# A change to a kernel

A Trainium2 kernel in raw Bass. Each change is traced through the code before it is run; then its result is given, and at the end why.

## The inputs

From the reference program:

~~~python
D_MODEL = 1024
BATCH = 1
SEQ = 256
DEPTH = 2
HEAD_DIM = 64
N_MIXERS = 2
DSW_GROUPS = ((128, 1), (512, 4), (2048, 16))
DSW_N_GROUPS = len(DSW_GROUPS)
DSW_HEADS_PER_GROUP = D_MODEL // (2 * HEAD_DIM)
DSW_HEADS = DSW_N_GROUPS * DSW_HEADS_PER_GROUP
DSW_OUT_WIDTH = DSW_HEADS_PER_GROUP * HEAD_DIM
MOBA_HEADS = D_MODEL // HEAD_DIM
MOBA_BLOCK = 256
MOBA_TOPK = 3
MOBA_Q_CHUNK = 32
D_FF = 4 * D_MODEL
REL_BUCKETS = 32
REL_MAX_DISTANCE = 2048
BIAS_HEADS = max(DSW_HEADS, MOBA_HEADS)
N_A_LAYERS = (DEPTH + 1) // 2
N_B_LAYERS = DEPTH // 2
EPS = 1e-6
NEG = -1e30
SCALE = HEAD_DIM ** -0.5
CTX_LEN = 256
GRID_W = 64
ROPE_THETA = 10000.0
QBLK = 128
A_HEADS = (D_MODEL // 2) // HEAD_DIM
A_KV_HEADS = A_HEADS // 4
A_WIDTH = A_HEADS * HEAD_DIM
B_WIDTH = D_MODEL - A_WIDTH
CONV_WIDTH = 31
AB_IN = A_WIDTH + 2 * A_KV_HEADS * HEAD_DIM + 2 * B_WIDTH
C_HEADS = (D_MODEL // 2) // HEAD_DIM
C_KV_HEADS = C_HEADS // 4
C_WIDTH = C_HEADS * HEAD_DIM
WINDOW = 128
def setup_inputs(seed=0):
    out = dict(first_inputs(seed))
    for name, value in second_inputs(seed + 1).items():
        if name != "x":
            out[name + "_2"] = value
    return out
def setup_inputs(seed=0):
    import zlib
    import numpy as np
    out = dict(_drawn_inputs(seed))
    spreads = {}
    factors = {'norm_mix': 4.647,
     'norm_ffn': 3.232,
     'a_q_gain': 8.0,
     'a_k_gain': 8.0,
     'b_q_gain': 8.0,
     'b_k_gain': 8.0,
     'ctx_2': 3.723,
     'mod_b_2': 2.802,
     'ln1_g_2': 8.0,
     'ln2_g_2': 5.759,
     'q_norm_a_2': 8.0,
     'k_norm_a_2': 8.0,
     'conv_b_2': 8.0,
     'conv_ln_g_2': 8.0,
     'conv_ln_b_2': 8.0,
     'q_norm_c_2': 8.0,
     'k_norm_c_2': 22.826,
     'sink_c_2': 8.0,
     'pool_scale_2': 8.0,
     'rt_grp_b_2': 8.0,
     'rt_exp_b_2': 8.0}
    for name, (base, spread) in spreads.items():
        noise = np.random.default_rng([zlib.crc32(name.encode()), seed]).standard_normal(out[name].shape)
        drawn = base * np.exp(spread * noise) if base else spread * noise
        out[name] = jnp.asarray(drawn.astype(out[name].dtype))
    for name, factor in factors.items():
        out[name] = (out[name] * factor).astype(out[name].dtype)
    return out
~~~

## The kernel

This version passes the check below. Parts that the changes do not touch are left out, as marked.

~~~python
from contextlib import ExitStack
import numpy as np
import concourse.bass as bass
from concourse import mybir
def Record(**fields):
    return type("Record", (), fields)
F32, I32, U32 = mybir.dt.float32, mybir.dt.int32, mybir.dt.uint32
ALU, ACT, AX = mybir.AluOpType, mybir.ActivationFunctionType, mybir.AxisListType.X
P = 128
D = 1024
KD = D // P
SEQ = CTX = 256
# ... lines 13 to 16 left out
BANK = 512
# ... lines 18 to 30 left out
NE = EG * EPG
CAP = 64
# ... lines 33 to 37 left out
MID = 8
# ... lines 39 to 121 left out
    def tiles(self, n, trips=1):
# ... lines 123 to 140 left out
def build(nc, ins, out):
    ctx = ExitStack()
    with ctx:
# ... lines 144 to 151 left out
        def shared(kind, **totals):
            if kind not in kinds:
                kinds[kind] = (sems(kind, " ".join(totals)), {n: 0 for n in totals})
            sem_set, base = kinds[kind]
            before = Record(**base)
            for n, total in totals.items():
                base[n] += total
            return sem_set, before
# ... lines 160 to 171 left out
        modrow = sb("modrow", [P, BANK])
# ... lines 173 to 177 left out
        PS = ctx.enter_context(nc.psum_tensor("PS", [P, 8, BANK], F32))
# ... lines 179 to 202 left out
        rows_d = dram("rows_d", (SEQ + CTX, 4, D))
        mod_d = dram("mod_d", (2, 2, 6 * D))
        R = Ring()
# ... lines 206 to 209 left out
        for l in range(2):
            head = R.tiles(5)
            body = R.tiles(16)
            tail = R.tiles(7)
# ... lines 214 to 230 left out
        used = [sem(f"tile_used{s}") for s in range(RING)]
# ... lines 232 to 235 left out
        def tile_used(eng, tile, i=0):
            eng.wait_ge(used[tile.slot], use(tile, i) + 1)
# ... lines 238 to 270 left out
        def act_norm_sums(act, n, tiles=(0, 1)):
# ... lines 272 to 275 left out
        def act_norm_sum(act, n, t):
# ... lines 277 to 279 left out
            root(act, n.root[:, t:t + 1], n.total[:, t:t + 1], D).then_inc(n.s.root, 1)
# ... lines 281 to 298 left out
        def norm_out(eng, n, half):
            for k in range(4 * half, 4 * half + 4):
# ... lines 301 to 309 left out
                elif b is None:
                    eng.tensor_scalar(dst, src, g, None, ALU.mult).then_inc(n.s.out, 1)
                else:
                    eng.tensor_scalar(dst, src, g, b, ALU.mult, ALU.add).then_inc(n.s.out, 1)
# ... lines 314 to 399 left out
        def dve_qkv(dve, q, between=None):
            own = own_steps(dve)
            for u, w in enumerate(q.units):
# ... lines 403 to 418 left out
                if w.qk.rope is None:
                    for c in range(w.qk.dup):
                        ins = dve.tensor_tensor(dst[:, :, c, :], src, inv, ALU.mult)
# ... lines 422 to 436 left out
                for c in range(w.qk.dup):
                    ins = dve.tensor_tensor(dst[:, :, c, :], r[1], r[2], ALU.add)
# ... lines 439 to 537 left out
        def dve_pairs(dve, a, between=None):
# ... lines 539 to 555 left out
            def plain_tops(i):
# ... lines 557 to 559 left out
                dve.tensor_scalar(pair_col(3, i), pair_col(0, i), -SCALE, None, ALU.mult).then_inc(s.top, 1)
            for i in range(n + 2):
# ... lines 562 to 570 left out
                if i < n:
# ... lines 572 to 578 left out
                    for u in range(2):
                        p = a.probs(i, u)
                        dve.tensor_scalar(p, p, pair_col(2, i)[:, u:u + 1], None, ALU.mult).then_inc(s.normed, 1)
# ... lines 582 to 615 left out
        def dve_proj(dve, x, units=None):
            for u, w in enumerate(x.units):
# ... lines 618 to 622 left out
                if w.gate is not None:
                    dve.tensor_tensor(gated, src, w.gate, ALU.mult).then_inc(x.s.gated, 1)
# ... lines 625 to 636 left out
        def pe_ffn(pe, f, tail=None):
# ... lines 638 to 673 left out
            for j in range(1, FF_TILES - 3):
                first, mod_a, mod_b, second = T.body[4 * (j - 1):4 * j]
# ... lines 676 to 696 left out
        def act_ffn(act, f, tail=None):
# ... lines 698 to 711 left out
        def dve_ffn(dve, f, rows=None, tail=None):
            s, b0 = f.s, f.b
            def hidden_out(j):
                for b in range(2):
                    dve.wait_ge(s.relu, b0.relu + 2 * j + b + 1)
                    dve.tensor_tensor(hiddenT[:, j % 2, 2 * b:2 * b + 2, :].rearrange("p a b -> p (a b)"),
                                      relu[:, b, :], relu[:, b, :], ALU.mult).then_inc(s.hidden, 1)
            def mod_part(r, b, tile, i, ks):
                base = b0.mod_step + (2 * r + b) * MOD_STEPS
                for k in ks:
                    for v in range(2):
# ... lines 723 to 725 left out
                        else:
                            dve.wait_ge(s.mod_step, base + n - 1)
                            ins = dve.scalar_tensor_tensor(acc, w, silu_c[:, k, v:v + 1], acc, ALU.mult, ALU.add)
                        ins.then_inc(used[tile.slot] if n == MOD_STEPS else s.mod_step, 1)
            def mod_row(r):
# ... lines 731 to 734 left out
                dve.tensor_tensor(modrow[:, :], PS[:, 2 + r % 2, :], modbias[:, :], ALU.add).then_inc(s.mod_row, 1)
# ... lines 736 to 759 left out
        def pool_ffn(pool, f):
            s, b0 = f.s, f.b
            for r in range(MOD_N // 2):
                if r:
                    pool.wait_ge(s.mod_row, b0.mod_row + r)
                for b in range(2):
                    cols = slice((2 * r + b) * BANK, (2 * r + b + 1) * BANK)
                    pool.dma_start(modbias[64 * b:64 * b + 64, :],
                                   ins["mod_b_2"][f.l:f.l + 1, cols].to_broadcast([64, BANK])).then_inc(s.mod_bias, 16)
                pool.wait_ge(s.mod_row, b0.mod_row + r + 1)
                for b in range(2):
                    cols = slice((2 * r + b) * BANK, (2 * r + b + 1) * BANK)
                    pool.dma_start(mod_d[f.l, :, cols], modrow[64 * b:64 * b + 64:32, :]).then_inc(s.mod_out, 16)
# ... lines 773 to 859 left out
        def mid_used(eng, tile):
            if tile.slot is None:
                eng.wait_ge(tile.done, tile.done_at)
            else:
                tile_used(eng, tile)
        def pe_moe(pe, m):
# ... lines 866 to 895 left out
            def gate_up(u, gate, up, gate_done, up_done):
                xT = XgT[:, u, :].rearrange("p (k c) -> p k c", k=KD)
                gate, up = columns_of(gate), columns_of(up)
                for k in range(KD):
                    g = pe.matmul(PS[0:CAP, u, :], xT[:, k, :], gate[k], start=(k == 0), stop=(k == KD - 1))
                    if k == KD - 1:
                        g.then_inc(gate_done, 1) if gate_done is not None else None
# ... lines 903 to 910 left out
            def down(u, tile, done):
# ... lines 912 to 919 left out
            def inner(e, u, tiles, i=0):
                gate, up = tiles
# ... lines 922 to 925 left out
            def outer(e, u, dn, i=0):
                pe.wait_ge(s.hT, b0.hT + e + 1)
                pe.wait_ge(s.y_copied, b0.y_copied + e + 1)
# ... lines 929 to 949 left out
            def middle(e, M):
                for u, gate, up, dn in ((1, M.gate_a, M.up_a, M.down_a), (0, M.gate_b, M.up_b, M.down_b)):
                    pe.wait_ge(s.xT, b0.xT + e + 1)
                    mid_ready(pe, gate)
                    mid_ready(pe, up)
                    gate_up(u, gate, up, mid_done(gate), mid_done(up))
                    tokens_in(1 - u, MID + 1)
                    pe.wait_ge(s.hT, b0.hT + e)
                    pe.wait_ge(s.y_copied, b0.y_copied + e)
                    mid_ready(pe, dn)
                    down(1 - u, dn, mid_done(dn))
                    hidden_turned(e)
                    e += 1
            with pe.Fori(0, MID) as i:
                both(i, W.body)
            middle(2 * MID + 1, m.mid)
            with pe.Fori(MID + 1, NE // 2 - 1) as i:
# ... lines 967 to 971 left out
            inner(NE - 1, 1, W.tail[0:2])
            outer(NE - 2, 0, W.tail[2])
            hidden_turned(NE - 1)
            outer(NE - 1, 1, W.tail[3])
            o = m.o
            with pe.If(extra > 0):
                with pe.Fori(0, extra) as i:
                    gate, up, dn = m.T.over
                    pe.wait_ge(o.gathered, (i + 1) * 16)
                    turn_x(0, o.step)
                    pe.wait_ge(o.step, i * STEPS + X_OUT)
                    pe.wait_ge(o.full, (i + 1) * 32)
                    gate_up(0, gate, up, None, o.step)
                    pe.wait_ge(o.step, i * STEPS + HIDDEN)
                    turn_h(o.step)
                    pe.wait_ge(o.step, i * STEPS + H_OUT)
                    pe.wait_ge(o.down_full, (i + 1) * 16)
                    down(0, dn, o.down)
                    pe.wait_ge(o.step, i * STEPS + Y_COPIED)
        def combine_order(T):
            return (2, 3, 0, 1)[4 - T:] if T == 4 else (0, 1)
        def act_moe(act, m):
# ... lines 994 to 1001 left out
            act.wait_ge(s.group_top, b0.group_top + 1)
            for t in range(T):
                act.activation(m.gexp[:, t, :], m.logits[:, t, 0:EG], ACT.Exp, bias=m.ngtop[:, t:t + 1],
# ... lines 1005 to 1011 stand in the diff
            spare_load(act, m, "gate_b", 1)
            def x_out(u, done):
                act.copy(XgT[:, u, :], PS[:, 4 + u, :]).then_inc(done, 1)
            def swish_gate(u, done):
                act.activation(swish[CAP:P, :], PS[0:CAP, u, :], ACT.Silu).then_inc(done, 1)
            def y_out(u, done):
                act.copy(Yo[:, u, :], PS[:, 2 + u, :]).then_inc(done, 1)
            def gate_out(u, gate, i=0):
# ... lines 1020 to 1025 stand in the diff
                y_out(u, s.y_copied)
            W, last = m.T, NE // 2 - 1
            gate_out(0, W.head[0])
            gate_out(1, W.body[0])
            rows_out(0, W.body[2], first=True)
            gate_out(0, W.body[3])
            rows_out(1, W.body[5], first=True)
            def both(i, B):
                gate_out(1, B[0], i)
                rows_out(0, B[2], i)
                gate_out(0, B[3], i)
                rows_out(1, B[5], i)
            def middle(M):
# ... lines 1039 to 1047 stand in the diff
            with act.Fori(MID + 1, last) as i:
                both(i, W.rest)
# ... lines 1050 to 1056 stand in the diff
            o = m.o
            with act.If(extra > 0):
                with act.Fori(0, extra) as i:
                    act.wait_ge(o.step, i * STEPS + X_TURNED)
# ... lines 1061 to 1069 stand in the diff
            act.wait_ge(s.weights_ready, b0.weights_ready + 1)
            for n, t in enumerate(combine_order(T)):
                act.wait_ge(s.fetched[n], (b0.fetched0, b0.fetched2)[n // 2] + 16)
                act.activation(fetched[:, n, 0, :], fetched[:, n, 0, :], ACT.Copy, scale=m.wts[:, 0, t:t + 1])\
                   .then_inc(s.weighted, 1)
        def dve_moe(dve, m, first=None, after=None):
            s, b0, T, n = m.s, m.b, m.tiles, 2 * m.tiles
            step = own_steps(dve)
            def do(ins):
                step(ins)
                step.wait()
            def over(a, shape, *axes):
                for x in axes:
                    a = a.unsqueeze(x)
                return a.to_broadcast(shape)
            def flat(a):
                return a.rearrange("p a b -> p (a b)")
            dve.memset(Xg[0:CAP], 0.0).then_inc(s.cleared, 1)
            do(dve.memset(m.picked[:, T, :], 0.0))
            dve.wait_ge(s.logits, b0.logits + T // 2)
            dve.wait_ge(s.weights, b0.weights + 64)
            do(dve.tensor_tensor(m.logits, PS[:, 4, 0:T * (EG + NE)].rearrange("p (t e) -> p t e", t=T),
                                 over(m.rb, [P, T, EG + NE], 1), ALU.add))
            groups, shape = m.logits[:, :, 0:EG], [P, T, EG]
            do(dve.tensor_reduce(m.gtop, groups, AX, ALU.max))
            do(dve.tensor_tensor(m.gmark, groups, over(m.gtop, shape, 2), ALU.is_equal))
            do(dve.tensor_tensor(m.gmark, m.gmark, over(C("first"), shape, 1), ALU.mult))
            do(dve.tensor_reduce(m.gsel, m.gmark, AX, ALU.max))
            shape = [P, T, NE]
            do(dve.tensor_tensor(m.masked, over(C("group"), shape, 1), over(m.gsel, shape, 2), ALU.not_equal))
            do(dve.scalar_tensor_tensor(m.masked, m.masked, NEG, m.logits[:, :, EG:], ALU.mult, ALU.add))
            for t in range(T):
                do(dve.max(m.etop[:, t, :], m.masked[:, t, :]))
                do(dve.max_index(m.eidx[:, t, :], m.etop[:, t, :], m.masked[:, t, :]))
            do(dve.tensor_copy(m.esel, m.eidx[:, :, 0:2].rearrange("p t j -> p j t")))
            hot = m.hot.rearrange("p j t e -> p (j t) e")
            do(dve.tensor_tensor(hot, over(C("expert"), [P, n, NE], 1), over(flat(m.esel), [P, n, NE], 2),
                                 ALU.is_equal))
            dve.tensor_tensor(m.picked[:, 0:T, :], m.hot[:, 0], m.hot[:, 1], ALU.add).then_inc(s.picked, 1)
            dve.tensor_scalar(m.ngtop, m.gtop, -1.0, None, ALU.mult).then_inc(s.group_top, 1)
            dve.tensor_tensor(m.gap, m.etop[:, :, 1], m.etop[:, :, 0], ALU.subtract).then_inc(s.expert_gap, 1)
            code = [C("token")[:, 4 * j:4 * j + T] for j in range(2)]
            for j in range(2):
                do(dve.tensor_tensor(m.hot_token[:, j], m.hot[:, j], over(code[j], shape, 2), ALU.mult))
            dve.wait_ge(s.rank, b0.rank + 1)
            rank = PS[:, 5, 0:T * NE].rearrange("p (t e) -> p t e", t=T)
            for j in range(2):
                do(dve.tensor_tensor(m.tmp[:, j], m.hot[:, j], rank, ALU.mult))
            tmp, pos, turn = m.tmp.rearrange("p j t e -> p (j t) e"), flat(m.pos), flat(m.turn_no)
            do(dve.tensor_reduce(pos, tmp, AX, ALU.add))
            dve.tensor_tensor(m.slot_hot, over(C("slot"), [P, n, CAP], 1), over(pos, [P, n, CAP], 2),
                              ALU.is_equal).then_inc(s.placed, 1)
            full = T * P // CAP - 1
            do(dve.tensor_copy(m.count, PS[:, 5, T * NE:(T + 1) * NE]))
            do(dve.tensor_tensor(m.more[:, :, 0:full], over(m.count, [P, NE, full], 2),
                                 over(C("full")[:, 0:full], [P, NE, full], 1), ALU.is_gt))
            do(dve.tensor_reduce(m.extra, m.more[:, :, 0:full], AX, ALU.add))
            def rows_of(first, last, idx_done, row_done):
                dve.wait_ge(s.ids, b0.ids + 1 + 2 * (first > 0))
                idx_done(dve.tensor_scalar(m.idx[0:CAP, first:last], PS[0:CAP, 7, first:last], -0.25, PLACES / 4,
                                           ALU.mult, ALU.add))
                dve.wait_ge(s.ids, b0.ids + 2 + 2 * (first > 0))
                row_done(dve.tensor_scalar(m.row[:, first:last], PS[:, 7, first:last], -2.0, C("half"),
                                           ALU.mult, ALU.add))
            rows_of(0, NE, lambda ins: ins.then_inc(s.routed, 1), lambda ins: ins.then_inc(s.row_known, 1))
            def place_overflow():
                x = m.extra
                for i in range(5):
                    y, d = m.scan[i % 2], 1 << i
                    dve.tensor_copy(y[:, 0:d], x[:, 0:d])
                    do(dve.tensor_tensor(y[:, d:], x[:, d:], x[:, 0:NE - d], ALU.add))
                    x = y
                through = x
                do(dve.tensor_tensor(m.before, through, m.extra, ALU.subtract))
                start, blk, slot = flat(m.start), flat(m.blk), flat(m.slot)
                do(dve.tensor_tensor(tmp, hot, over(m.before, [P, n, NE], 1), ALU.mult))
                do(dve.tensor_reduce(start, tmp, AX, ALU.add))
                marks = m.more.rearrange("p a b -> p (a b)")[:, 0:n * full].rearrange("p (a b) -> p a b", b=full)
                do(dve.tensor_tensor(marks, over(pos, [P, n, full], 2), over(C("full")[:, 0:full], [P, n, full], 1),
                                     ALU.is_ge))
                do(dve.tensor_reduce(turn, marks, AX, ALU.add))
                do(dve.tensor_scalar(blk, turn, 0.0, -float(PLACES), ALU.is_equal, ALU.mult))
                do(dve.tensor_tensor(blk, blk, turn, ALU.add))
                do(dve.scalar_tensor_tensor(blk, start, -1.0, blk, ALU.add, ALU.add))
                do(dve.scalar_tensor_tensor(slot, turn, -float(CAP), pos, ALU.mult, ALU.add))
                do(dve.tensor_tensor(m.over_hot, over(C("block"), [P, n, OVER], 1), over(blk, [P, n, OVER], 2),
                                     ALU.is_equal))
                for j in range(2):
                    part = m.over_hot[:, j * T:(j + 1) * T, :]
                    do(dve.tensor_tensor(part, part, over(code[j], [P, T, OVER], 2), ALU.mult))
                dve.tensor_tensor(m.slot_hot, over(C("slot"), [P, n, CAP], 1), over(slot, [P, n, CAP], 2),
                                  ALU.is_equal).then_inc(s.placed, 1)
                r = slice(0, 1)
                do(dve.tensor_tensor(m.full_before[r], over(through[r], [1, OVER, NE], 1),
                                     C("over")[r].rearrange("p (b e) -> p b e", b=OVER), ALU.is_le))
                do(dve.tensor_reduce(m.regsf[r, 0:OVER], m.full_before[r], AX, ALU.add))
                do(dve.tensor_scalar(m.regsf[r, 0:OVER], m.regsf[r, 0:OVER], float(NE - 1), None, ALU.min))
                do(dve.tensor_copy(m.regsf[r, OVER:OVER + 1], through[r, NE - 1:NE]))
                dve.tensor_copy(m.regs[r], m.regsf[r]).then_inc(s.routed, 1)
            def weights():
                dve.wait_ge(s.expert_exp, b0.expert_exp + 1)
                dve.wait_ge(s.group_exp, b0.group_exp + T)
                do(dve.scalar_tensor_tensor(m.den, m.ratio, 1.0, m.gsum, ALU.add, ALU.mult))
                do(dve.reciprocal(m.wts[:, 0, :], m.den))
                do(dve.tensor_tensor(m.wts[:, 1, :], m.wts[:, 0, :], m.ratio, ALU.mult))
                dve.sem_inc(s.weights_ready, 1)
            def hidden(u, done):
                dve.tensor_tensor(hid[CAP:P, :], PS[CAP:P, u, :], swish[CAP:P, :], ALU.mult).then_inc(done, 1)
            def h_out(done):
                dve.tensor_copy(hidT.rearrange("p a b -> p (a b)"), PS[:, 6, 0:4 * CAP]).then_inc(done, 1)
            def tokens_out(e, u):
                dve.wait_ge(s.x_turned, b0.x_turned + e + 1)
                dve.tensor_copy(XgT[:, u, :], PS[:, 4 + u, :]).then_inc(s.xT, 1)
            def hidden_out(e, u, up, i=0):
                dve.wait_ge(s.swish, b0.swish + e + 1)
                tile_used(dve, up, i)
# ... lines 1186 to 1191 stand in the diff
            hidden_out(0, 0, m.T.head[1])
            weights()
# ... lines 1194 to 1210 stand in the diff
            with dve.Fori(MID + 1, NE // 2 - 1) as i:
                both(i, m.T.rest)
            rows_of(NE, NB, lambda ins: ins.then_inc(s.routed, 1), lambda ins: ins.then_inc(s.row_known, 1))
# ... lines 1214 to 1219 stand in the diff
                    dve.wait_ge(o.step, i * STEPS + SWISH)
                    dve.wait_ge(o.step, i * STEPS + GATE_UP)
# ... lines 1222 to 1236 stand in the diff
        def router_loads(pool, m):
            pool.dma_start(m.rw[:, :, 0:EG], ins["rt_grp_w_2"][m.l].rearrange("(k p) e -> p k e", p=P))\
                .then_inc(m.s.weights, 16)
            pool.dma_start(m.rw[:, :, EG:], ins["rt_exp_w_2"][m.l].rearrange("(k p) e -> p k e", p=P))\
                .then_inc(m.s.weights, 16)
            pool.dma_start(m.rb[:, 0:EG], ins["rt_grp_b_2"][m.l:m.l + 1, :].to_broadcast([P, EG]))\
                .then_inc(m.s.weights, 16)
            pool.dma_start(m.rb[:, EG:], ins["rt_exp_b_2"][m.l:m.l + 1, :].to_broadcast([P, NE]))\
                .then_inc(m.s.weights, 16)
        def pool_moe(pool, m, beside=None, gates_in=None):
# ... lines 1247 to 1250 left out
            def gather(u, blk, done):
                pool.indirect_dma_start(out=Xg[0:CAP, u, :], out_offset=None, in_=tokens_d,
                                        in_offset=bass.IndirectOffsetOnAxis(ap=m.idx[0:CAP, blk:blk + 1], axis=0),
                                        bounds_check=SEQ + CTX - 1, oob_is_err=False).then_inc(done, 16)
            def scatter(u, blk, done):
                pool.indirect_dma_start(out=half_rows,
                                        out_offset=bass.IndirectOffsetOnAxis(ap=m.row[:, blk:blk + 1], axis=0),
                                        in_=Yo[:, u, :], in_offset=None,
                                        bounds_check=8 * (SEQ + CTX) - 1, oob_is_err=False).then_inc(done, 16)
            half_rows = rows_d.rearrange("t j (h c) -> (t j h) c", h=2)
            pool.wait_ge(s.cleared, b0.cleared + 1)
            for e in range(NE + 4):
                if e < NE:
# ... lines 1264 to 1269 stand in the diff
                    pool.wait_ge(s.routed, b0.routed + 3)
                    extra = pool.value_load(m.regs[0:1, OVER:OVER + 1], min_val=0, max_val=m.over)
                    pool.wait_ge(s.x_turned, b0.x_turned + NE - 1)
                    with pool.If(extra > 0):
                        gather(0, NE, m.o.gathered)
                if e >= 4:
                    if e == 4:
# ... lines 1277 to 1283 stand in the diff
            pool.wait_ge(s.row_known, b0.row_known + 2)
            o = m.o
            def overflow_rows(i):
                with pool.If(extra > i):
                    if i:
                        gather(0, NE + i, o.gathered)
                    pool.wait_ge(o.step, i * STEPS + Y_COPIED)
                    scatter(0, NE + i, o.y_stored)
                    pool.wait_ge(o.y_stored, (i + 1) * 16)
                    if i + 1 < m.over:
                        overflow_rows(i + 1)
            overflow_rows(0)
            for u in range(2):
                pool.wait_ge(s.y_stored[u], b0.y_stored0 + NE // 2 * 16)
            pool.sem_inc(s.stored, 1)
# ... lines 1299 to 1304 stand in the diff
        kT2 = area(12288, 2, SEQ + CTX)
        v2 = area(13312, 4, P)
        W2 = 15872
        rope_bufs = dict(normed=area(W2, 3, BANK), squares=area(W2 + 1536, 2, BANK),
# ... lines 1309 to 1313 left out
        gates = area(10240, 2, D)
# ... lines 1315 to 1318 left out
            return modT[:, c:c + KD]
        def gain_of(l, j, which):
            c = ((l * 2 + j) * 2 + which) * KD
            return modg[:, c:c + KD]
# ... lines 1323 to 1329 stand in the diff
        L = second[0]
        L.nc = norm_stage(cx, XT[:, :, SEQ:SEQ + CTX], gain_of(0, 1, 0), shift_of(0, 1, 0),
                          [(s_cx, 16)] + mod_ready)
        L.nx = norm_stage(hx, XT[:, :, 0:SEQ], gain_of(0, 0, 0), shift_of(0, 0, 0), f_b.done + mod_ready)
# ... lines 1334 to 1345 left out
        L.qc = qkv_stage(XT, attention_units(Tq, Tk, (2, 3), (2, 3), "q_norm_a_2", "k_norm_a_2"), hold=True, **rope_bufs)
        L.q = qkv_stage(XT, attention_units(Tq, Tk, (0, 1), (0, 1), "q_norm_a_2", "k_norm_a_2"), **rope_bufs)
        def grouped_steps(tiles, out, keys_of, bias_of=None):
            steps = []
            for p in range(4):
                kv = p // 2
                for t in range(tiles):
                    k0, k1 = keys_of(t)
                    halves = [slice(u * HD, (u + 1) * HD) for u in range(2)]
                    steps.append(Record(
                        pair=p, width=k1 - k0, out=out[:, p, t * P:(t + 1) * P],
                        scores=[(u, 0, qT2[h, p, t * P:(t + 1) * P], kT2[h, kv, k0:k1]) for u, h in enumerate(halves)],
# ... lines 1358 to 1378 left out
        DIAGS = 2 * D // P
# ... lines 1380 to 1382 left out
        L.at = second_attention(grouped_steps(4, ot_ab, lambda t: (0, 512) if t < 2 else (SEQ, SEQ + CTX)),
                                L.qc.done + L.q.done + glu_done, 6, biased=False)
# ... lines 1385 to 1389 left out
        L.pr = proj_stage(lambda k: ot_ab[:, k, :] if k < 4 else MT[:, k, :], out_units(T_abo, (2, 3), (0, 1)),
                          L.at.done, temp=area(12288, 2, BANK))
        L.nc2 = norm_stage(cx, XT[:, :, SEQ:SEQ + CTX], gain_of(0, 1, 1), shift_of(0, 1, 1),
                           [(L.pr.s.added, L.pr.b.added + 4)])
        L.nx2 = norm_stage(hx, XT[:, :, 0:SEQ], gain_of(0, 0, 1), shift_of(0, 0, 1), L.pr.done)
        L = second[1]
        L.nc = norm_stage(cx, XT[:, :, SEQ:SEQ + CTX], gain_of(1, 1, 0), shift_of(1, 1, 0), [])
        L.nx = norm_stage(hx, XT[:, :, 0:SEQ], gain_of(1, 0, 0), shift_of(1, 0, 0), [], bank=4, col=8,
                          spare=area(12544, D))
# ... lines 1399 to 1401 left out
        L.q = qkv_stage(XT, units, **rope_bufs)
# ... lines 1403 to 1411 left out
        L.at = second_attention(
            grouped_steps(2, MT1, lambda t: (0, 512), lambda t: band[:, t:t + 1, :]),
            L.q.done + [(s_band.loaded, 16), (s_nsinks, 1)], 7,
            sinks=lambda p, u, sign: sinks[:, (1 - sign) // 2, 2 * p:2 * p + 2][:, u if isinstance(u, slice) else slice(u, u + 1)])
        L.pr = proj_stage(lambda k: MT1[:, k, :], out_units(T_cdo, (0, 1)), L.at.done + [(s_pool.out, 4)])
        L.nx2 = norm_stage(hx, XT[:, :, 0:SEQ], gain_of(1, 0, 1), shift_of(1, 0, 1), L.pr.done)
        Xg = area(4096, 2, D)
# ... lines 1419 to 1421 left out
        hidT = area(12288, 4, CAP)
        Yo = area(12544, 2, BANK)
        token_rows = area(6144, 2, D)
# ... lines 1425 to 1427 left out
        spare_pieces = (
            dict(down_a=[(area(0, 4, D), 0)],
                 gate_b=[(modacc[:, :, :], 0), (xn[:, :, :].rearrange("p a (b c) -> p (a b) c", c=BANK), 4)],
                 up_b=[(eighths(16576, 4), 0), (eighths(10240, 4), 4)]),
            dict(gate_a=[(eighths(8192, 4), 0), (eighths(15616, 4), 4)],
                 down_a=[(area(0, 4, D), 0)],
                 gate_b=[(modacc[:, :, :], 0), (xn[:, :, :].rearrange("p a (b c) -> p (a b) c", c=BANK), 4)],
                 up_b=[(eighths(17664, 3), 0), (modbias[:, :].rearrange("p (a b) -> p a b", a=1), 3),
                       (eighths(10240, 4), 4)]))
        def moe_stage(l, tiles, T):
            m = Record(l=l, tiles=tiles, T=T, over=blocks_most(tiles * P) - NE)
            m.blocks = NE + m.over
            T2, E = tiles // 2 * 16, NE // 2 * 16
            m.s, m.b = shared("moe", token_turned=tiles, token_copied=tiles, token_stored0=T2, token_stored1=T2,
                              weights=64, logits=tiles // 2, group_top=1, group_exp=tiles, expert_gap=1, expert_exp=1,
                              picked=1, rank=1, placed=2, ids=4, routed=3, row_known=2, cleared=1, gathered0=E, gathered1=E,
# ... lines 1444 to 1450 stand in the diff
            all_loaded = m.b.spare_loaded + 16 * sum(len(pieces) for pieces in spare_pieces[l].values())
            m.spare = {}
            for n, part in enumerate([p for p in ("gate_a", "down_a", "gate_b", "up_b") if p in spare_pieces[l]]):
                pieces = spare_pieces[l][part]
                columns = [piece[:, k, :] for piece, _ in pieces for k in range(piece.shape[1])]
                m.spare[part] = Record(slot=None, pieces=pieces, columns=columns, rows=pieces[0][0],
                                       loaded=m.s.spare_loaded, loaded_at=all_loaded,
                                       done=m.s.spare_used, done_at=m.b.spare_used + n + 1)
            m.mid = Record(**{**T.mid, **m.spare})
            m.s.gathered, m.s.y_stored = (m.s.gathered0, m.s.gathered1), (m.s.y_stored0, m.s.y_stored1)
            m.s.fetched = (m.s.fetched0, m.s.fetched1, m.s.fetched2, m.s.fetched3)
            m.s.token_stored = (m.s.token_stored0, m.s.token_stored1)
            n, col = 2 * tiles, [RT]
            def take(*shape, dt=None):
# ... lines 1465 to 1467 left out
                return a if dt is None else a.bitcast(dt)
            m.rw = modrow[:, 0:KD * (EG + NE)].rearrange("p (k e) -> p k e", k=KD)
            m.rb = modrow[:, KD * (EG + NE):(KD + 1) * (EG + NE)]
# ... lines 1471 to 1482 left out
            m.slot_hot, m.over_hot = take(n, CAP), take(n, OVER)
# ... lines 1484 to 1488 left out
        moes = [moe_stage(0, 4, T_moe[0]),
                moe_stage(1, 2, T_moe[1])]
        second[1].nc.ready = [(moes[0].s.combined, moes[0].b.combined + 2), (s_mod.copied, 2), (s_mod.gain, 8)]
        second[1].nx.ready = moes[0].done
        fetched = area(0, 4, 2, D)
# ... lines 1494 to 1534 left out
        def _(sp):
            def load(tile, src, i=0):
                assert tile.first or isinstance(i, int)
                if tile.first:
                    sp.wait_ge(used[tile.slot], use(tile, i))
# ... lines 1540 to 1545 left out
            def ffn_loads(l, T):
                w1, w2, mw = ins["ffn_w1"][l], ins["ffn_w2"][l], ins["mod_w_2"][l]
                def rows(j):
# ... lines 1549 to 1563 left out
            sp.dma_start(hx[:, :, :], ins["x"][0].rearrange("(t p) d -> p t d", p=P)).then_inc(s_x, 16)
            sp.dma_start(const[:, :], ins["shape_table"]).then_inc(s_const, 16)
            load(T_aqkv[0], columns(ins["a_w_qkv"][0], 0))
            sp.wait_ge(s_diag, 32)
# ... lines 1568 to 1583 left out
            def moe_loads(m):
# ... lines 1585 to 1606 left out
                sp.wait_ge(m.s.routed, m.b.routed + 2)
                extra = sp.value_load(m.regs[0:1, OVER:OVER + 1], min_val=0, max_val=m.over)
                def overflow_loads(i):
                    with sp.If(extra > i):
                        e = sp.value_load(m.regs[0:1, i:i + 1], min_val=0, max_val=NE - 1)
                        for n, (t, (name, k)) in enumerate(zip(m.T.over, names)):
                            sp.wait_ge(used[t.slot], t.times)
# ... lines 1614 to 1616 left out
                        sp.wait_ge(m.o.full, 32 * (i + 1))
                        sp.wait_ge(m.o.down_full, 16 * (i + 1))
                        sp.wait_ge(m.o.down, i + 1)
# ... lines 1620 to 1631 left out
            for n, t in enumerate(combine_order(2)):
                sp.wait_ge(moes[1].s.combined, moes[1].b.combined + n + 1)
                sp.dma_start(out[0][t * P:(t + 1) * P, :], hx[:, t, :]).then_inc(s_out, 16)
            sp.wait_ge(s_out, 32)
        @block.tensor
        def _(pe):
# ... lines 1638 to 1654 left out
            def turn_mod(l, bank):
                pe.wait_ge(s_mod.rows, 16 * (l + 1))
# ... lines 1657 to 1775 left out
        def _(act):
# ... lines 1777 to 1862 left out
            act.wait_ge(moes[0].s.combined, moes[0].b.combined + 3)
# ... lines 1864 to 1885 left out
        def _(dve):
# ... lines 1887 to 1925 left out
            def rope_tables(L):
                dve.wait_ge(L.s.rope_loaded, L.b.rope_loaded + 48)
                for v in range(2):
                    gain = rope_gain[:, v, :]
                    tab = rope_tab[:, v, 0, :].rearrange("p (t d) -> p t d", t=2)
                    dve.tensor_tensor(tab, rope_src[:, 0, :].rearrange("p (t d) -> p t d", t=2),
                                      gain.unsqueeze(1).to_broadcast([P, 2, HD]), ALU.mult).then_inc(L.s.rope_ready, 1)
                    tab = rope_tab[:, v, 1, :].rearrange("p (t d) -> p t d", t=2)
                    src = rope_src[:, 1, :].rearrange("p (t d) -> p t d", t=2)
                    for a, b in ((0, HD // 2), (HD // 2, 0)):
                        dve.tensor_tensor(tab[:, :, a:a + HD // 2], src[:, :, a:a + HD // 2],
                                          gain[:, b:b + HD // 2].unsqueeze(1).to_broadcast([P, 2, HD // 2]),
                                          ALU.mult).then_inc(L.s.rope_ready, 1)
# ... lines 1939 to 1947 left out
            def gated(stream, c):
# ... lines 1949 to 1951 left out
                dve.tensor_tensor(glu[:, c, stream, TAPS // 2:TAPS // 2 + SEQ], PS[:, 4 + 2 * (c % 2), 0:SEQ],
                                  sig[:, c % 2, 0:SEQ], ALU.mult).then_inc(s_glu.out, 1)
# ... lines 1954 to 1971 left out
            dve.wait_ge(L0.s.rope_ready, L0.b.rope_ready + 6)
# ... lines 1973 to 1996 left out
            dve.wait_ge(L0.s.gate1, L0.b.gate1 + 32)
# ... lines 1998 to 2012 left out
            dve.wait_ge(L1.s.rope_ready, L1.b.rope_ready + 6)
# ... lines 2014 to 2016 left out
            dve.tensor_scalar(sinks[:, 1, :], sinks[:, 0, :], -1.0, None, ALU.mult).then_inc(s_nsinks, 1)
            dve.wait_ge(s_nsinks, 1)
            dve_pairs(dve, L1.at)
            dve.wait_ge(L1.s.gate1, L1.b.gate1 + 16)
# ... lines 2021 to 2025 left out
        def _(pool):
# ... lines 2027 to 2050 left out
            def mod_rows(l):
                pool.dma_start(modrows[0:96, l, :], mod_d[l].rearrange("j (r c) -> (j r) c", c=P))\
                    .then_inc(s_mod.rows, 16)
# ... lines 2054 to 2061 left out
            L0, L1 = second
            def rope_loads(L, q_name, k_name):
                pool.dma_start(rope_src.rearrange("p a b -> p (a b)"), ins["shape_rope"]).then_inc(L.s.rope_loaded, 16)
                for v, name in enumerate((q_name, k_name)):
                    pool.dma_start(rope_gain[:, v, :], ins[name][0:1, :].to_broadcast([P, HD]))\
                        .then_inc(L.s.rope_loaded, 16)
            def gate_loads(L, which, streams, sem):
                c = slice((3 * which + 2) * D, (3 * which + 3) * D)
                for j in range(streams):
                    pool.dma_start(gates[:, j, :], mod_d[L.l, j:j + 1, c].to_broadcast([P, D])).then_inc(sem, 16)
# ... lines 2072 to 2077 left out
            router_loads(pool, moes[0])
# ... lines 2079 to 2085 left out
            gate_loads(L0, 0, 2, L0.s.gate1)
            def next_layer():
                router_loads(pool, moes[1])
                rope_loads(L1, "q_norm_c_2", "k_norm_c_2")
            pool_moe(pool, moes[0], beside=next_layer, gates_in=lambda: gate_loads(L0, 1, 2, L0.s.gate2))
            at(pool, *moes[0].done)
            pool.dma_start(band.rearrange("p a b -> p (a b)"), ins["shape_window"].rearrange("p a b -> p (a b)"))\
                .then_inc(s_band.loaded, 16)
            pool.dma_start(pool_w, ins["pool_w_2"][0].rearrange("g c d -> c g d")).then_inc(s_band.weights, 16)
            pool.dma_start(sinks[:, 0, :], ins["sink_c_2"][0:1, :].to_broadcast([P, 8])).then_inc(s_band.sinks, 16)
            at(pool, *L1.nc.read)
# ... lines 2097 to 2103 stand in the diff
    nc = bacc.Bacc("TRN2", target_bir_lowering=False, num_devices=1)
    table, diag, rope, window, band = shape_constants()
    arrays = {name: np.ascontiguousarray(a) for name, a in inputs.items()}
    arrays.update(shape_table=table, shape_diag=diag, shape_rope=rope, shape_window=window, shape_pool=band)
    ins = {name: nc.dram_tensor(name, a.shape, mybir.dt.from_np(a.dtype), kind="ExternalInput").ap()
           for name, a in arrays.items()}
    out = nc.dram_tensor("out", (1, SEQ, D), F32, kind="ExternalOutput").ap()
    build(nc, ins, out)
    return run(nc, [arrays], core_ids=[0]).results[0]["out"]
~~~

## The check

Each version is built for the chip and then run in the instruction-level simulator with its race detector on. The run must end, and the outputs must be finite and agree with the reference within bounds. A version can fail by a data race, a semaphore race, a deadlock, NaN or inf, wrong values, a read of memory that it has not written, or a refusal by the build. The simulator fills memory that was never written with NaN and refuses most reads of bytes that still belong to an earlier tile.

## Change 1, to the kernel above

~~~diff
--- before.py
+++ after.py
@@ -1005,7 +1005,8 @@
                                accum_out=m.gsum[:, t:t + 1]).then_inc(s.group_exp, 1)
             act.wait_ge(s.expert_gap, b0.expert_gap + 1)
             act.activation(m.ratio, m.gap, ACT.Exp).then_inc(s.expert_exp, 1)
-            act.sem_inc(s.y_copied, 2)
+            if T == 4:
+                act.sem_inc(s.y_copied, 2)
             for u in range(2):
                 act.wait_ge(s.gathered[u], b0.gathered0 + 16)
             spare_load(act, m, "down_a", 0)
@@ -1020,6 +1021,8 @@
                 tile_used(act, gate, i)
                 swish_gate(u, s.swish)
             def rows_out(u, dn, i=0, first=False):
+                if T == 2:
+                    return
                 tile_used(act, dn, i)
                 if not first:
                     act.wait_ge(s.y_stored[u], b0.y_stored0 + i * 16)
@@ -1039,9 +1042,10 @@
                 for u, gate, dn in ((1, M.gate_a, M.down_a), (0, M.gate_b, M.down_b)):
                     mid_used(act, gate)
                     swish_gate(u, s.swish)
-                    mid_used(act, dn)
-                    act.wait_ge(s.y_stored[1 - u], b0.y_stored0 + MID * 16)
-                    y_out(1 - u, s.y_copied)
+                    if T == 4:
+                        mid_used(act, dn)
+                        act.wait_ge(s.y_stored[1 - u], b0.y_stored0 + MID * 16)
+                        y_out(1 - u, s.y_copied)
             with act.Fori(1, MID) as i:
                 both(i, W.body)
             middle(m.mid)
@@ -1050,7 +1054,7 @@
             act.wait_ge(s.routed, b0.routed + 2)
             extra = act.value_load(m.regs[0:1, OVER:OVER + 1], min_val=0, max_val=m.over)
             gate_out(1, W.tail[0])
-            for u in range(2):
+            for u in range(2 if T == 4 else 0):
                 tile_used(act, W.tail[2 + u])
                 act.wait_ge(s.y_stored[u], b0.y_stored0 + last * 16)
                 y_out(u, s.y_copied)
@@ -1061,9 +1065,10 @@
                     x_out(0, o.step)
                     act.wait_ge(o.step, i * STEPS + GATE_UP)
                     swish_gate(0, o.step)
-                    act.wait_ge(o.down, i + 1)
-                    act.wait_ge(s.y_stored[0], b0.y_stored0 + NE // 2 * 16)
-                    y_out(0, o.step)
+                    if T == 4:
+                        act.wait_ge(o.down, i + 1)
+                        act.wait_ge(s.y_stored[0], b0.y_stored0 + NE // 2 * 16)
+                        y_out(0, o.step)
                     act.wait_ge(o.y_stored, (i + 1) * 16)
             if T == 4:
                 act_root_table(act)
@@ -1186,6 +1191,22 @@
                 hidden(u, s.hidden)
                 dve.wait_ge(s.h_turned, b0.h_turned + e + 1)
                 h_out(s.hT)
+            def y_gated(u, done):
+                dve.tensor_tensor(Yo[:, u, :], PS[:, 2 + u, :], modrow[:, :], ALU.mult).then_inc(done, 1)
+            def rows_out(u, dn, i, stored=None):
+                if T == 4:
+                    return
+                tile_used(dve, dn, i)
+                dve.wait_ge(s.y_stored[u], b0.y_stored0 + (i if stored is None else stored) * 16)
+                y_gated(u, s.y_copied)
+            def rows_out_mid(u, dn):
+                if T == 4:
+                    return
+                mid_used(dve, dn)
+                dve.wait_ge(s.y_stored[u], b0.y_stored0 + MID * 16)
+                y_gated(u, s.y_copied)
+            if T == 2:
+                dve.sem_inc(s.y_copied, 2)
             tokens_out(0, 0)
             place_overflow()
             tokens_out(1, 1)
@@ -1194,17 +1215,22 @@
             def both(i, B):
                 tokens_out(2 * i + 2, 0)
                 hidden_out(2 * i + 1, 1, B[1], i)
+                rows_out(0, B[2], i)
                 tokens_out(2 * i + 3, 1)
                 hidden_out(2 * i + 2, 0, B[4], i)
+                rows_out(1, B[5], i)
             def middle(e, M):
-                for u, up in ((1, M.up_a), (0, M.up_b)):
+                for u, up, dn in ((1, M.up_a, M.down_a), (0, M.up_b, M.down_b)):
                     tokens_out(e + 1, 1 - u)
                     dve.wait_ge(s.swish, b0.swish + e + 1)
                     mid_used(dve, up)
                     hidden(u, s.hidden)
                     dve.wait_ge(s.h_turned, b0.h_turned + e + 1)
                     h_out(s.hT)
+                    rows_out_mid(1 - u, dn)
                     e += 1
+            if T == 2:
+                dve.wait_ge(second[1].s.gate2, second[1].b.gate2 + 32)
             with dve.Fori(0, MID) as i:
                 both(i, m.T.body)
             middle(2 * MID + 1, m.mid)
@@ -1214,6 +1240,8 @@
             dve.wait_ge(s.routed, b0.routed + 2)
             extra = dve.value_load(m.regs[0:1, OVER:OVER + 1], min_val=0, max_val=m.over)
             hidden_out(NE - 1, 1, m.T.tail[1])
+            for u in range(2):
+                rows_out(u, m.T.tail[2 + u], 0, NE // 2 - 1)
             o = m.o
             with dve.If(extra > 0):
                 with dve.Fori(0, extra) as i:
@@ -1222,15 +1250,23 @@
                     hidden(0, o.step)
                     dve.wait_ge(o.step, i * STEPS + H_TURNED)
                     h_out(o.step)
+                    if T == 2:
+                        dve.wait_ge(o.down, i + 1)
+                        dve.wait_ge(s.y_stored[0], b0.y_stored0 + NE // 2 * 16)
+                        y_gated(0, o.step)
             if first:
                 first()
-            dve.wait_ge(second[m.l].s.gate2, second[m.l].b.gate2 + 16 * (T // 2))
+            if T == 4:
+                dve.wait_ge(second[0].s.gate2, second[0].b.gate2 + 32)
             for n, t in enumerate(combine_order(T)):
                 res, rows = (hx, cx)[t // 2][:, t % 2, :], fetched[:, n]
                 dve.wait_ge(s.weighted, b0.weighted + n + 1)
+                if n == 0:
+                    dve.wait_ge(s.fetched_second, b0.fetched_second + 16)
                 do(dve.scalar_tensor_tensor(rows[:, 1, :], rows[:, 1, :], m.wts[:, 1, t:t + 1], rows[:, 0, :],
                                             ALU.mult, ALU.add))
-                do(dve.tensor_tensor(rows[:, 1, :], rows[:, 1, :], gates[:, t // 2, :], ALU.mult))
+                if T == 4:
+                    do(dve.tensor_tensor(rows[:, 1, :], rows[:, 1, :], gates[:, t // 2, :], ALU.mult))
                 dve.tensor_tensor(res, res, rows[:, 1, :], ALU.add).then_inc(s.combined, 1)
                 if after:
                     after(n)
@@ -1264,6 +1300,12 @@
                     if e >= 2:
                         pool.wait_ge(s.x_turned, b0.x_turned + e - 1)
                     gather(e % 2, e, s.gathered[e % 2])
+                if e == 2 and T == 2:
+                    c = 5 * D
+                    for h in range(2):
+                        pool.dma_start(modrow[h * CAP:(h + 1) * CAP, :],
+                                       mod_d[m.l, 0:1, c + h * BANK:c + (h + 1) * BANK].to_broadcast([CAP, BANK]))\
+                            .then_inc(second[1].s.gate2, 16)
                 if e == 6 and beside:
                     beside()
                 if e == NE:
@@ -1277,7 +1319,7 @@
                         pool.wait_ge(s.row_known, b0.row_known + 1)
                     pool.wait_ge(s.y_copied, b0.y_copied + e - 1)
                     scatter(e % 2, e - 4, s.y_stored[e % 2])
-                if e == NE + 2:
+                if e == NE + 2 and gates_in:
                     pool.wait_ge(s.spare_used, b0.spare_used + len(m.spare))
                     gates_in()
             pool.wait_ge(s.x_turned, b0.x_turned + NE)
@@ -1299,6 +1341,10 @@
         def fetch_rows(sp, m):
             sp.wait_ge(m.s.stored, m.b.stored + 1)
             for n, t in enumerate(combine_order(m.tiles)):
+                if n == 0:
+                    for j, done in enumerate((m.s.fetched[0], m.s.fetched_second)):
+                        sp.dma_start(fetched[:, 0, j, :], rows_d[t * P:(t + 1) * P, j, :]).then_inc(done, 16)
+                    continue
                 sp.dma_start(fetched[:, n, :, :], rows_d[t * P:(t + 1) * P, 0:2, :]).then_inc(m.s.fetched[n], 16)
         cx = area(8192, 2, D)
         qT2 = area(10240, 4, SEQ + CTX)
@@ -1323,7 +1369,7 @@
         second = [Record(l=l) for l in range(2)]
         for L in second:
             l = L.l
-            L.s, L.b = shared("layer", rope_loaded=48, rope_ready=6, gate1=16 * (2 - l), gate2=16 * (2 - l))
+            L.s, L.b = shared("layer", rope_loaded=48, rope_ready=6, gate1=16 * (2 - l), gate2=32)
         s_mod = sems("mod", "rows turned copied gain")
         s_cx = sem("ctx_loaded")
         mod_ready = [(s_mod.copied, 1), (s_mod.gain, 4)]
@@ -1444,7 +1490,7 @@
                               x_turned=NE, xT=NE, swish=NE, hidden=NE, h_turned=NE, hT=NE, y_copied=NE + 2,
                               y_stored0=E, y_stored1=E, stored=1, combined=tiles,
                               fetched0=16, fetched1=16, fetched2=8 * (tiles - 2), fetched3=8 * (tiles - 2),
-                              weighted=tiles, weights_ready=1, spare_used=3 + l,
+                              weighted=tiles, weights_ready=1, fetched_second=16, spare_used=3 + l,
                               spare_loaded=16 * sum(len(pieces) for pieces in spare_pieces[l].values()))
             m.o = sems(f"over{l}", "full down_full down gathered step y_stored")
             m.done = [(m.s.combined, m.b.combined + tiles)]
@@ -2097,7 +2143,7 @@
             pool.dma_start(pool_tab.rearrange("p a b c -> p (a b c)"), ins["shape_pool"]).then_inc(s_band.table, 16)
             at(pool, *L1.at.done)
             gate_loads(L1, 0, 1, L1.s.gate1)
-            pool_moe(pool, moes[1], gates_in=lambda: gate_loads(L1, 1, 1, L1.s.gate2))
+            pool_moe(pool, moes[1])
 def kernel(**inputs):
     import concourse.bacc as bacc
     from concourse.bass_utils import run_bass_kernel_spmd as run
~~~

### Trace

1. Hunks in order.
- `act_moe`: for T==2, ScalarE drops `sem_inc(s.y_copied, 2)`, every `y_out` (PS banks 2 and 3 to `Yo`) and the waits on down tiles, `y_stored` and `o.down` that went with them.
- `dve_moe`: adds `y_gated` = PS[2+u] * `modrow` into `Yo`, `rows_out`, `rows_out_mid`, the initial increment of 2, a `gate2` wait, tail and overflow copies, and a `fetched_second` wait. The gate multiply in the combine stays only for T==4.
- `pool_moe`: at e==2 with T==2, two DMAs write `modrow` and increment `gate2`. `gates_in` becomes optional, and the `spare_used` wait goes with it.
- `fetch_rows`: n==0 is split into two DMAs on two semaphores.
- Totals: layer 1 `gate2` becomes 32, and `fetched_second=16` is new.
- The last call loses `gates_in`.

2. Arithmetic. The old form was gate*(w0*r0 + w1*r1). The new form scatters gate*r and then weights it, which is equal up to rounding. `half_rows` splits D into halves of 512, and the `row` offset adds `C("half")` over 128 partitions. CAP = 64, so the lower partitions hold one half and the upper the other, provided the constant follows that order. `modrow[h*CAP:(h+1)*CAP]` takes columns 5D + h*512, and `gate_loads(L, 1, ...)` used (3*1+2)*D = 5D with j = 0. `DEPTH`'s second layer has two tiles, both x, so stream 0 is right. The overflow path also uses `y_gated`, so no row is left ungated.

3. Is `modrow` still needed when pool overwrites it? `m.rw` and `m.rb` live there: (8+1)*(EG+NE) columns. PE reads `m.rw` for the logits; VectorE reads `m.rb` in the first add. Pool reaches e==2 after `wait_ge(s.x_turned, b0.x_turned + 1)`. That increment follows, on PE, the logits matmuls, and it needs gather 0, whose `m.idx` VectorE writes after the bias add, with `do` waiting each step. Both reads are closed. `router_loads(pool, moes[1])` ran during the first MoE, and its completion is required by `s.weights`. Layer 1's `spare_pieces` name `modbias`, `modacc` and `xn`, not `modrow`. Lines 1471 to 1482 are left out; the visible allocations after them use `take`.

4. Are the gates in place before the first product? `gate2` counts 32 from layer 0 and then 2*16. Layer 1's base is 32, so VectorE waits for 64, the full count of both DMAs. It stands before `Fori(0, MID)`, and the first `y_gated` is in trip 0. Layer 0 waits for 32. Could the wait deadlock? Before it VectorE has done `tokens_out` 0 and 1 and `hidden_out(0)`; pool at e==2 needs only x_turned 1. No cycle.

5. Count of `y_copied`. Layer 1: 2 from `sem_inc`, 16 from the first loop (0..15), 2 from the middle (16, 17), 12 from trips 9..14 (18..29) and 2 from the tail: 34 = NE+2. Layer 0 still gets all 34 from ScalarE. Every layer 0 wait, up to pool's e = 35 asking 34, lies before `stored`, `combined` and hence before VectorE's first layer 1 increment. No mixed increments.

6. Does VectorE now block on PE while PE blocks on VectorE? PE per expert e, as `middle` prints it: gate_up(e), tokens_in, down(e-1), hidden_turned(e). VectorE: tokens_out(e+1), hidden(e), h_out(e), then rows_out(e-1). `h_out(e)` needs the hidden turn issued after down(e-1), so the down VectorE asks for is already behind it. PE's down(e) asks `y_copied` e+1, that is copies 0..e-2. At e = 1 it is met by the initial 2. At e = 17: 18 = 2 + 16 copies (0..15), made before. Tail: down(31) asks 32 = 2 + 30 copies (0..29), while VectorE's copy 30 waits only for down(30). PE's `both` is left out; its tail and middle agree with this order.

7. VectorE against pool. Copy k=2i waits for i scatters from Yo[0], the last being expert k-2, issued at pool trip k+2 after a wait for x_turned k+1. Trip 0: the value is the base, met at once. Middle: experts 16 and 17 wait MID*16 = 8 scatters, experts 0..14 and 1..15. Trip 14: expert 29 needs scatter 27, pool trip 31, before the `routed + 3` wait at trip 32. That third `routed` comes from `rows_of(NE, NB)`, which VectorE issues before the tail. Copy 30 needs scatter 28 at pool trip 32, and by then `routed` is 3. Copy 31 needs scatter 29 at trip 33. No cycle.

8. What did the removed ScalarE waits protect? `swish` is a single buffer. `gate_out` waits for gate(e+1), which PE issues after hidden_turned(e), and that turn needs hidden(e); the overwrite is ordered without `rows_out`. Banks 2 and 3 are guarded by `tile_used` or `mid_used` before the read and `y_copied` before the next write. First use of those banks: down(0) also waits for `hT`, after token copies, stores and gathers.

9. `Yo`, area(12544, 2, 512), spans 12544..13568 and overlaps old attention and norm buffers. PE reads of `kT2` and `v2` precede down(0) in PE order; the Trainium skill's TensorE page states that MATMULs complete in program order, and VectorE waits on the down tile. ScalarE's earlier work is passed by `expert_exp` in `weights()`.

10. Removed pool wait on `spare_used`. It protected `gates` at 10240, no longer written here. Fetches write 0..4096, which overlap spare `down_a`. They wait for `stored`, behind `y_stored`, behind `y_copied`, behind `mid_used(dve, dn)`, whose `done_at` is that part's count. Closed.

11. Overflow, T==2. Trip 0: VectorE `h_out`, PE down, `o.down` 1, `y_stored[0]` base+256 (expert 30's scatter), then `y_gated` gives the Y_COPIED step. Trip 1: could `Yo[0]` be overwritten under scatter 0? VectorE needs trip 1's SWISH, which ScalarE gives after `wait_ge(o.y_stored, (i + 1) * 16)`. Ordered. PE waits Y_COPIED before its next trip.

12. Split fetch. ScalarE touches `[:, 0, 0, :]` after fetched[0] +16, and VectorE reads `[:, 0, 1, :]` after `fetched_second` +16; layer 1's base is 16. Later n reach VectorE through `weighted`. The two DMAs use separate semaphores, so no count is shared.

13. Operand rules. `y_gated` has one PSUM and one SBUF input, both [128, 512] from partition 0, output fp32 to SBUF, which the skill's PSUM page allows (at most one PSUM tensor input). One extra semaphore is needed; the total cannot be formed from the printed lines.

14. Forecast. No fault was found. The riskiest new access is the DMA into `modrow` over the router weights, closed by `pool.wait_ge(s.x_turned, b0.x_turned + e - 1)` at e==2. What is left is the unseen lines for `modrow` users and the semaphore total. The version is expected to pass.

Verdict before the run: it passes the check (chance of passing: 84 in 100).

### Result

The version passed the check.

## Why change 1 passed

A near version deadlocked:

~~~text
DeadlockException: Deadlock detected!
simulate(): machine quiescent with 7 timeline(s) still parked — deadlock:
  The program has branches, so an instruction said to be still to come may never run.
  Core 0: DVE is stuck at I-9633 (EventSemaphore, just before kernel.py:1195): tile_used4 (Sem110) is 45 and must be >= 60. Everything found on this core that adds to it has run; DVE I-8042 (TensorScalarPtr, kernel.py:728) is the last in program order.
[cut]
~~~

From that version to this one:

~~~diff
--- before.py
+++ after.py
@@ -1194,9 +1194,9 @@
             def y_gated(u, done):
                 dve.tensor_tensor(Yo[:, u, :], PS[:, 2 + u, :], modrow[:, :], ALU.mult).then_inc(done, 1)
-            def rows_out(u, dn, i):
+            def rows_out(u, dn, i, stored=None):
                 if T == 4:
                     return
                 tile_used(dve, dn, i)
-                dve.wait_ge(s.y_stored[u], b0.y_stored0 + i * 16)
+                dve.wait_ge(s.y_stored[u], b0.y_stored0 + (i if stored is None else stored) * 16)
                 y_gated(u, s.y_copied)
             def rows_out_mid(u, dn):
@@ -1242,5 +1242,5 @@
             hidden_out(NE - 1, 1, m.T.tail[1])
             for u in range(2):
-                rows_out(u, m.T.tail[2 + u], NE // 2 - 1 if T == 2 else 0)
+                rows_out(u, m.T.tail[2 + u], 0, NE // 2 - 1)
             o = m.o
             with dve.If(extra > 0):
~~~

The easiest place to break is the tail, where one loop number has two meanings. `rows_out(u, m.T.tail[2 + u], 0, NE // 2 - 1)` gives the tail tile index 0, since that tile is loaded once, and gives the scatter count 15 separately. ScalarE's old code did the same: `tile_used(act, W.tail[2 + u])` with the default `i=0`, beside `y_stored0 + last * 16`.

The near version passed `NE // 2 - 1` as the single `i`, so `tile_used(dve, dn, i)` asked for 15 more uses of that slot. Its message shows DVE parked just before the `y_gated` product: `tile_used4 (Sem110) is 45 and must be >= 60`, with everything found that adds to it already run. The gap of 15 is exactly `NE // 2 - 1` for NE = 32. The body of `use` is left out, so one count per index is read from that gap. The wait is likely the first tail call, u = 0, as the message does not name the call.

The rule comes from the code and the message: a wait above the last value its semaphore reaches never ends. The new gate load is also closed, by the wait for `gate2` at base 32 + 32 before the first product.

On a chip. No chip run of this version is shown, and a pass in the simulator leaves that open.

The trace in hindsight. The forecast was right. Steps 5 to 7 decided it: 34 increments of `y_copied`, and scatter waits that close through copies 30 and 31, all of which recount correctly. The trace never worked out the tile index of the tail calls: step 8 cites `tile_used` as a guard without checking that its argument is 0, the one point on which the near version hung. Step 6 rests on the left-out PE `both`, step 3 on left-out users of `modrow`, and step 2 on the unseen order of `C("half")`. The pass settles all three for the simulated inputs, and also the semaphore total left open in step 13. Whether the overflow path of step 11 ran is not shown.

To carry over. When copies move to another engine and a shared helper serves both a loop and its tail, check each use of the index separately: the tile-use wait counts that tile's own loads, while the store wait counts all earlier trips.
